# A change to a kernel

A Trainium2 kernel in raw Bass. Each change is traced through the code before it is run; then its result is given, and at the end why.

## The inputs

From the reference program:

~~~python
D_MODEL = 1024
BATCH = 1
SEQ = 1024
DEPTH = 2
CHUNK = 64
N_MIXERS = 3
HEAD_DIM = 64
ROPE_THETA = 10000.0
NORM_EPS = 1e-6
SWA_HEADS = D_MODEL // HEAD_DIM
SWA_KV_HEADS = SWA_HEADS // 8
SWA_GROUP = SWA_HEADS // SWA_KV_HEADS
SWA_WINDOW = 128
SWA_WINDOW_CHUNKS = SWA_WINDOW // CHUNK
SWA_KEYS = SWA_WINDOW_CHUNKS * CHUNK
SWA_Q_WIDTH = SWA_HEADS * HEAD_DIM
SWA_KV_WIDTH = SWA_KV_HEADS * HEAD_DIM
GMLP_BLOCK = 128
GMLP_WIDTH = 2 * D_MODEL
GMLP_GROUPS = 8
GMLP_GROUP_WIDTH = GMLP_WIDTH // GMLP_GROUPS
SB_HEADS = D_MODEL // HEAD_DIM
SB_BLOCK = 128
MLP_HIDDEN = 4 * D_MODEL
N_SWA_LAYERS = (DEPTH + N_MIXERS - 1) // N_MIXERS
N_GMLP_LAYERS = (DEPTH + N_MIXERS - 2) // N_MIXERS
N_SB_LAYERS = (DEPTH + N_MIXERS - 3) // N_MIXERS
MAX_POS_OFFSET = 4096
kernel_name = 'hybrid_chunk_causal_swa_gmlp_stickbreaking_trunk'
~~~

The reference program's inputs, by name, type and shape:

~~~text
x: float32 [1, 1024, 1024]
c: float32 [1, 1024]
positions: int32 [1, 1024]
norm1_gain: float32 [2, 1024]
norm2_gain: float32 [2, 1024]
mod_w: float32 [2, 1024, 6144]
mod_b: float32 [2, 6144]
swa_w_qkv: float32 [1, 1024, 1280]
swa_q_gain: float32 [1, 64]
swa_k_gain: float32 [1, 64]
swa_sinks: float32 [1, 16]
swa_w_o: float32 [1, 1024, 1024]
gmlp_w_uv: float32 [1, 1024, 4096]
gmlp_v_gain: float32 [1, 2048]
gmlp_w_s: float32 [1, 8, 128, 128]
gmlp_s_bias: float32 [1, 8, 128]
gmlp_w_o: float32 [1, 2048, 1024]
sb_w_qkv: float32 [0, 1024, 3072]
sb_w_o: float32 [0, 1024, 1024]
mlp_w1: float32 [2, 1024, 4096]
mlp_w2: float32 [2, 4096, 1024]
~~~

## The kernel

This version passes the check below. Parts that the changes do not touch are left out, as marked.

~~~python
import concourse.bass as bass
from concourse import mybir
from contextlib import ExitStack
D = 1024
S = 1024
P = 128
KC = D // P
HALF = 512
HEADS, KV, HD = 16, 2, 64
GROUP = HEADS // KV
CHUNK = 64
NCH = S // CHUNK
# ... lines 13 to 16 left out
VCH = GWIDTH // P
# ... lines 18 to 24 left out
LAG = 3
U_Q, U_K, U_V = 0, KC, KC + 1
U_WO = KC + 2
U_MLP = [U_WO + KC, 0]
U_GV = U_MLP[0] + 2 * KC * MLP_GROUPS
U_GU = U_GV + VCH
U_MLP[1] = U_GU + 2 * 2 * KC
# ... lines 32 to 38 stand in the diff
    X = mybir.AxisListType.X
    ctx = ExitStack()
    with ctx:
        def sb(name, shape, dt=f32, where=ctx):
            return where.enter_context(nc.sbuf_tensor(name, shape, dt))
        def sem(name):
            return ctx.enter_context(nc.semaphore(name))
        x = sb("x", [P, KC, S])
# ... lines 47 to 49 left out
        ident = sb("ident", [P, P])
        ones = sb("ones", [P, P])
        colt = sb("colt", [P, cols.shape[1]])
        mod = sb("mod", [P, PARTS, KC])
        amp = sb("amp", [P, 4, KC])
        cond = sb("cond", [P, 3, KC])
        vmean = sb("vmean", [P, KC, 2])
        vscale = sb("vscale", [P, 2, KC])
# ... lines 58 to 65 stand in the diff
            kf = sb("kf", [HD, KV, PAD + S], f32, attn)
            vt = sb("vt", [P, PAD + S], f32, attn)
            v_s = sb("v_s", [P, NCH, P], f32, attn)
# ... lines 69 to 74 stand in the diff
                ob = sb("ob", [P, 2, S], f32, rope)
            qf = sb("qf", [HD, 2, HALF], f32, attn)
            pr = sb("pr", [P, 2, 4, P + 1], f32, attn)
            pt = sb("pt", [P, 2, HALF], f32, attn)
            v_w = sb("v_w", [P, 2, P], f32, attn)
            small = sb("small", [P, 2, 4, 4], f32, attn)
        with ExitStack() as late:
            mod_late = sb("mod_late", [P, 2 * KC, S], where=late)
        with ExitStack() as gv:
            v_out = sb("v_out", [P, 2, S], f32, gv)
            v_stat = sb("v_stat", [P, KC, VCH, 6], f32, gv)
        hid_hi = sb("hid_hi", [P, KC, S], f32r)
        hid_lo = sb("hid_lo", [P, KC, S], f32r)
        with ExitStack() as gu:
            ws = sb("ws", [P, 4, P], f32, gu)
            bias = sb("bias", [P, 4, P], f32, gu)
            vf = sb("vf", [P, 2, KC, P], f32, gu)
            u_t = sb("u_t", [P, S], f32, gu)
        mod_acc = sb("mod_acc", [P, S])
        tmp = sb("tmp", [P, 2, S])
        mod_t = sb("mod_t", [P, 2, S])
        sumsq = mod_t[:, 1, :]
        pp = [ctx.enter_context(nc.psum_tensor(f"pp{i}", [P, S], f32)) for i in range(4)]
        ngain = lambda n: colt[:, KC * n:KC * n + KC]
        mod_b = lambda part: colt[:, 4 * KC + KC * part:4 * KC + KC * part + KC]
        o = 4 * KC + PARTS * KC
        qgain_a, qgain_b, kgain = (colt[:, o + i:o + i + 1] for i in range(3))
        inv_freq = colt[:, o + 3:o + 4]
        eps = colt[:, o + 4:o + 5]
        vgain0 = o + 5
        sink0 = vgain0 + VCH
        sel_q = colt[:, sink0 + 8:sink0 + 12]
        sel_k = colt[:, sink0 + 12:sink0 + 14]
        raw_in = [sem("raw_in0"), sem("raw_in1")]
        hi_done, lo_done = sem("hi_done"), sem("lo_done")
        gemm = sem("gemm")
# ... lines 111 to 118 stand in the diff
        mt_used = sem("mt_used")
        mf_used = sem("mf_used")
        mod_mm, mod_done = sem("mod_mm"), sem("mod_done")
        sq_done, ss_done = sem("sq_done"), sem("ss_done")
        half_mm, xa_done = sem("half_mm"), sem("xa_done")
        sqa_done, ssa_done = sem("sqa_done"), sem("ssa_done")
        ss_mm, sd_done, rs_done = sem("ss_mm"), sem("sd_done"), sem("rs_done")
        rb_done, bc_done = sem("rb_done"), sem("bc_done")
        t_done, nh_done, h_done = sem("t_done"), sem("nh_done"), sem("h_done")
# ... lines 128 to 152 left out
        def static(*v):
            return all(isinstance(i, int) for i in v)
        def split_count(n, half, k):
            return KC + 2 * KC * (n - 1) + KC * half + k + 1
        def squares(n):
            return (KC, 2 * KC, (2 + MLP_GROUPS) * KC, (4 + MLP_GROUPS) * KC)[n]
        def columns_of(half):
            return slice(HALF * half, HALF * half + HALF)
# ... lines 161 to 178 stand in the diff
            def save_q(j):
                sp.wait_ge(q_roped, j + 1)
                for i in range(4):
                    head = 4 * (j % 2) + i
                    for part, src in ((0, oa), (1, ob)):
                        sp.dma_start(q_dram[:, j // 2, 32 * part:32 * part + 32, head, :].rearrange("n d t -> d n t"),
                                     src[32 * i:32 * i + 32, j % 2, :].rearrange("d (n t) -> d n t", t=CHUNK)).then_inc(q_out, 16)
            with sp.Fori(1, 3) as pair:
# ... lines 187 to 195 left out
            def load_q(t, n, g):
                if not static(t) or t >= 2:
                    sp.wait_ge(sc_mm, t - 1)
                sp.dma_start(qf[:, g, :], q_dram[n, g]).then_inc(qf_in[g], 16)
            sp.wait_ge(q_out, 16 * 8 * 4)
            sp.wait_ge(k_roped, 2)
# ... lines 202 to 209 left out
            for n in range(KC):
                sp.wait_ge(evac[n % 2], (UNITS - KC + n) // 2 + 1)
                sp.dma_start(out[n], x[:, n, :]).then_inc(saved, 16)
            sp.wait_ge(saved, 16 * KC)
        @block.gpsimd
        def _(pool):
            def split_lo(pair, s):
                pool.wait_ge(hi_done, pair * 2 + (s + 1))
                nc.gpsimd.tensor_tensor(out=w_lo[:, s, :, :], in0=w_raw[:, s, :, :],
                                        in1=w_hi[:, s, :, :].bitcast(f32), op=ALU.subtract).then_inc(lo_done, 1)
# ... lines 220 to 225 left out
            def normalise(t, g):
                pool.wait_ge(p_sum, t + 1)
                nc.gpsimd.tensor_tensor(out=pr[:, g, :, 0:P], in0=pr[:, g, :, 0:P],
                                        in1=small[:, g, 3, :].unsqueeze(2).to_broadcast([P, 4, P]),
                                        op=ALU.mult).then_inc(p_norm, 1)
# ... lines 231 to 237 left out
        def _(act):
            def split_hi(pair, s):
                act.wait_ge(raw_in[s], pair * 16 + 16)
                if not static(pair) or pair:
                    act.wait_ge(gemm, pair * 2 + (s - 1))
                nc.scalar.activation(w_hi[:, s, :, :], w_raw[:, s, :, :], ACT.Copy).then_inc(hi_done, 1)
            def load_mod(q, slot):
                if not static(q) or q >= 2:
                    act.wait_ge(mt_used, q - 1)
                late = 0 if static(q) and q < RING_MLP else 2 * KC
                act.dma_start(mod_t[:, slot, :], mod_w[q + (2 * KC + late)]).then_inc(mt_in[slot], 16)
            def square(k, s):
                nc.scalar.activation(tmp[:, s, :], x[:, bass.ds(k, 1), :].rearrange("p a s -> p (a s)"),
                                     ACT.Square).then_inc(sq_done, 1)
            def deviations(n, half):
# ... lines 253 to 265 stand in the diff
                    nc.scalar.activation(tmp[:, s, columns_of(half)], x[:, KC - 2 + s, columns_of(half)],
                                         ACT.Square).then_inc(sq_done if half else sqa_done, 1)
                def high(k, s, half):
                    act.wait_ge(t_done, k + split_count(n, half, 0))
                    nc.scalar.activation(h_hi[:, bass.ds(k, 1), columns_of(half)].rearrange("p a s -> p (a s)"),
                                         tmp[:, s, columns_of(half)], ACT.Identity,
                                         bias=mod[:, 3 * n, bass.ds(k, 1)]).then_inc(nh_done, 1)
                square_half(0, 0)
                square_half(1, 0)
                deviations(n, 0)
# ... lines 276 to 282 stand in the diff
                split_hi(pair + 1, 1)
                square_half(1, 1)
                for k in range(4, 6):
                    high(k, k % 2, 0)
                deviations(n, 1)
                for k in range(6, KC):
                    high(k, k % 2, 0)
# ... lines 290 to 295 stand in the diff
                if k % 2 == 0:
                    act.wait_ge(x_ld[k // 2], 16)
                if k >= 2:
                    act.wait_ge(ss_done, k - 1)
                square(k, k % 2)
            act.wait_ge(const_in, 48)
            for half in range(2):
# ... lines 303 to 309 stand in the diff
                                     bias=eps, scale=1.0 / HD).then_inc(q_sd, 1)
                act.wait_ge(q_rc, j + 1)
                spread = tmp[:, 1, :].rearrange("p (b r h d) -> p b r h d", b=KC, h=heads, d=HD // 2)
                for r in range(4 // heads):
                    ins = nc.scalar.activation(spread[:, :, r, :, :],
                                               inv[:, 0:heads * KC].rearrange("p (b h) -> p b h", h=heads)
                                               .unsqueeze(3).to_broadcast([P, KC, heads, HD // 2]), ACT.Copy)
                ins.then_inc(q_rb, 1)
            load_mod(0, 0)
            load_mod(1, 1)
            for j in range(4):
# ... lines 321 to 325 left out
                nc.scalar.activation(qa[:, slot, :], pp[0][:, :], ACT.Copy).then_inc(evac[0], 1)
# ... lines 327 to 335 left out
                nc.scalar.activation(tmp[:, 0, :], qa[:, slot, :], ACT.Square).then_inc(q_sq, 1)
                act.wait_ge(evac[1], j + 1)
                nc.scalar.activation(tmp[:, 1, :], qb[:, slot, :], ACT.Square).then_inc(q_sq, 1)
                load_mod(4 * j + 3, 1) if j == 0 else load_mod(4 * j + 2, 0)
                if j == 0:
                    act.wait_ge(angle, 1)
                    nc.scalar.activation(cos[:, :], cos[:, :], ACT.Sin).then_inc(trig, 1)
                    nc.scalar.activation(sin[:, :], sin[:, :], ACT.Sin).then_inc(trig, 1)
# ... lines 344 to 348 left out
            nc.scalar.activation(qa[:, 0, :], pp[0][:, :], ACT.Copy).then_inc(evac[0], 1)
            act.wait_ge(q_roped, 4)
            act.wait_ge(evac[0], U_K // 2 + 1)
            nc.scalar.activation(tmp[:, 0, :], qa[:, 0, :], ACT.Square).then_inc(q_sq, 1)
# ... lines 353 to 355 left out
            act.dma_start(qb[0:64, 0, :], qa[64:128, 0, :]).then_inc(k_swap, 16)
            act.dma_start(qb[64:128, 0, :], qa[0:64, 0, :]).then_inc(k_swap, 16)
# ... lines 358 to 360 left out
            for j in range(4):
                act.wait_ge(v_tr, j + 1)
                nc.scalar.activation(v_s[:, 4 * j:4 * j + 4, :],
                                     pp[3][:, 0:HALF].rearrange("p (n c) -> p n c", n=4), ACT.Copy).then_inc(v_cp, 1)
            act.wait_ge(k_roped, 2)
            for g in range(KV):
                for part in range(2):
                    act.dma_start(kf[32 * part:32 * part + 32, g, PAD:],
                                  oa[64 * part + 32 * g:64 * part + 32 * g + 32, 0, :]).then_inc(kf_in, 16)
            def probs_copy(t, g):
# ... lines 371 to 373 left out
                nc.scalar.activation(pt[:, g, :], pp[1][:, HALF * g:HALF * g + HALF], ACT.Copy).then_inc(p_cp, 1)
# ... lines 375 to 415 left out
            for part in range(2):
                act.dma_start(mod_late[:, KC * part:KC * part + KC, :],
                              mod_w[4 * KC + KC * part:4 * KC + KC * part + KC].rearrange("q p s -> p q s")).then_inc(late_in[part], 16)
            residual(U_WO // 2, count=3)
            closing(U_WO // 2 + 3, 1)
            def mlp(layer):
                pair0 = U_MLP[layer] // 2
                c0 = KC * MLP_GROUPS * layer
                def group(g, last=False):
                    with act.Fori(0, 4) as i:
                        for s in range(2):
# ... lines 427 to 433 left out
                            nc.scalar.activation(tmp[:, s, :], pp[s][:, :], ACT.Relu).then_inc(relu, 1)
                            split_hi(pair + 1, s)
                            act.wait_ge(evac[s], pair + 1)
                            nc.scalar.activation(hid_hi[:, bass.ds(i * 2 + s, 1), :].rearrange("p a s -> p (a s)"),
                                                 tmp[:, s, :], ACT.Copy).then_inc(hd_hi, 1)
# ... lines 439 to 450 left out
            def v_unit(i, s):
# ... lines 452 to 457 left out
                nc.scalar.activation(tmp[:, s, :], pp[s][:, :], ACT.Gelu).then_inc(evac[s], 1)
            def v_copy(c, s, before):
# ... lines 460 to 464 left out
                act.dma_start(v_dram[c], v_out[:, s, :]).then_inc(v_saved[s], 16)
# ... lines 466 to 479 left out
            nc.scalar.activation(vscale[:, 0, :], vmean[:, :, 1], ACT.Sqrt, bias=eps).then_inc(v_sd, 1)
# ... lines 481 to 483 left out
            for kb in range(2):
                act.wait_ge(ss_done, kb * KC + (2 + MLP_GROUPS) * KC)
                groups = bass.ds(kb * 4, 4)
                act.dma_start(ws[0:64, :, :], ws_in[groups, 0:64, :].rearrange("g j i -> j g i")).then_inc(ws_ld, 16)
                act.dma_start(ws[64:128, :, 64:128],
                              ws_in[groups, 64:128, 64:128].rearrange("g j i -> j g i")).then_inc(ws_ld, 16)
                act.dma_start(bias[:, :, :], bias_in[groups].rearrange("g p i -> p g i")).then_inc(ws_ld, 16)
                with act.Fori(0, 4) as i:
                    for s in range(2):
# ... lines 493 to 495 left out
                        act.dma_start(vf[:, s, :, :], v_dram[c].rearrange("p (b f) -> p b f", b=KC)).then_inc(vf_in[s], 16)
# ... lines 497 to 507 left out
        def _(dve):
            chain = [0]
            def own(ins):
                chain[0] += 1
                ins.then_inc(dv, 1)
                dve.wait_ge(dv, chain[0])
            V = nc.vector
            def add_square(idx, s, first=False):
                dve.wait_ge(sq_done, idx + 1)
                dve.wait_ge(ss_done, idx) if not static(idx) or idx else None
                V.tensor_tensor(out=sumsq, in0=sumsq, in1=tmp[:, s, :], op=ALU.add).then_inc(ss_done, 1)
            def scale_add(tile, k, counter):
                V.scalar_tensor_tensor(out=mod_acc[:, :], in0=tile, scalar=cond[:, 2, bass.ds(k, 1)],
                                       in1=mod_acc[:, :], op0=ALU.mult, op1=ALU.add).then_inc(counter, 1)
            def mod_step(q, k, slot, loads):
                dve.wait_ge(mt_in[slot], loads * 16)
                if not static(q) or q:
# ... lines 525 to 531 stand in the diff
                V.memset(mod_acc[:, :], 0.0).then_inc(acc_zero, 1)
                dve.wait_ge(acc_zero, part)
            def deviations(n, half):
                dve.wait_ge(sd_done, 2 * n + half + 1)
                own(V.reciprocal(inv[:, 4 * half:4 * half + 4], root[:, 4 * half:4 * half + 4]))
                V.tensor_tensor(out=mod_t[:, 0, columns_of(half)].rearrange("p (b m) -> p b m", m=P),
                                in0=ident[:, :].unsqueeze(1).to_broadcast([P, 4, P]),
# ... lines 539 to 570 stand in the diff
                    xn = x[:, KC - 2 + s, columns_of(half)]
                    V.scalar_tensor_tensor(out=xn, in0=pp[s][:, columns_of(half)], scalar=mod[:, gate, KC - 2 + s:KC - 1 + s],
                                           in1=xn, op0=ALU.mult, op1=ALU.add).then_inc(evac[s] if half else xa_done, 1)
                def add_half(s, half):
                    before = squares(n) - 2
                    dve.wait_ge(*((sq_done, before + s + 1) if half else (sqa_done, 2 * n - 1 + s)))
                    dve.wait_ge(*((ssa_done, 2 * n - 1) if s and not half else (ss_done, before + s * half)))
                    V.tensor_tensor(out=sumsq[:, columns_of(half)], in0=sumsq[:, columns_of(half)],
                                    in1=tmp[:, s, columns_of(half)], op=ALU.add).then_inc(ss_done if half else ssa_done, 1)
                def scaled(k, s, half):
                    if not static(k) or k >= 2:
                        dve.wait_ge(h_done, k + (split_count(n, half, 0) - 2))
                    V.scalar_tensor_tensor(out=tmp[:, s, columns_of(half)],
                                           in0=x[:, bass.ds(k, 1), columns_of(half)].rearrange("p a s -> p (a s)"),
                                           scalar=amp[:, n, bass.ds(k, 1)], in1=pp[2][:, columns_of(half)],
                                           op0=ALU.mult, op1=ALU.mult).then_inc(t_done, 1)
                def low(k, s, half):
                    dve.wait_ge(nh_done, k + split_count(n, half, 0))
                    h_k = h_hi[:, bass.ds(k, 1), columns_of(half)].rearrange("p a s -> p (a s)")
                    V.scalar_tensor_tensor(out=h_lo[:, bass.ds(k, 1), columns_of(half)].rearrange("p a s -> p (a s)"),
                                           in0=tmp[:, s, columns_of(half)], scalar=mod[:, 3 * n, bass.ds(k, 1)],
                                           in1=h_k.bitcast(f32), op0=ALU.add, op1=ALU.subtract).then_inc(h_done, 1)
# ... lines 593 to 599 left out
                dve.wait_ge(bc_done, 2 * n + 1)
# ... lines 601 to 604 left out
                for k in range(KC):
                    low(k, k % 2, 0)
                    if k + 2 < KC:
                        scaled(k + 2, k % 2, 0)
                    for step in between.get(k, ()):
                        step()
                dve.wait_ge(bc_done, 2 * n + 2)
                scaled(0, 0, 1)
                scaled(1, 1, 1)
                with dve.Fori(0, KC // 2 - 1) as i:
                    for s in range(2):
                        low(i * 2 + s, s, 1)
                        scaled(i * 2 + (s + 2), s, 1)
                low(KC - 2, 0, 1)
                low(KC - 1, 1, 1)
            V.memset(vscale[:, 0, :], 0.0).then_inc(hid, 1)
            V.memset(vscale[:, 1, :], 0.0).then_inc(hid, 1)
            own(V.memset(sumsq, 0.0))
# ... lines 623 to 655 stand in the diff
            own(V.tensor_scalar(cos[:, :], sin[:, :], 1.0 / TWO_PI, MAGIC, ALU.mult, ALU.add))
            own(V.tensor_scalar(cos[:, :], cos[:, :], MAGIC, None, ALU.subtract))
            for part in (TWO_PI_1, TWO_PI_2, TWO_PI_3):
                own(V.scalar_tensor_tensor(out=sin[:, :], in0=cos[:, :], scalar=-part, in1=sin[:, :],
                                           op0=ALU.mult, op1=ALU.add))
            own(V.tensor_scalar(sin[:, :], sin[:, :], -PI, PI, ALU.max, ALU.min))
            own(V.scalar_tensor_tensor(out=cos[:, :], in0=sin[:, :], scalar=-1.0, in1=sin[:, :],
                                       op0=ALU.mult, op1=ALU.max))
            V.tensor_scalar(cos[:, :], cos[:, :], -1.0, PI / 2, ALU.mult, ALU.add).then_inc(angle, 1)
# ... lines 665 to 674 left out
            for j in range(4):
# ... lines 676 to 680 left out
                V.tensor_tensor(out=tmp[:, 0, :], in0=tmp[:, 0, :], in1=tmp[:, 1, :], op=ALU.add).then_inc(q_sum, 1)
# ... lines 682 to 685 left out
                V.tensor_tensor(out=tmp[:, 0, :], in0=cos[:, :], in1=pp[2][:, :], op=ALU.mult).then_inc(q_cs, 1)
                V.tensor_tensor(out=tmp[:, 1, :], in0=sin[:, :], in1=pp[2][:, :], op=ALU.mult).then_inc(q_cs, 1)
# ... lines 688 to 698 left out
                V.tensor_tensor(out=ob[:, slot, :], in0=qb[:, slot, :], in1=qa[:, slot, :], op=ALU.add).then_inc(q_roped, 1)
                mods(1)
            head_reciprocals(4, KV)
            V.scalar_tensor_tensor(out=qa[:, 0, :], in0=qa[:, 0, :], scalar=kgain, in1=pp[2][:, :],
                                   op0=ALU.mult, op1=ALU.mult).then_inc(k_normed, 1)
# ... lines 704 to 708 left out
            for r, op in ((slice(0, 64), ALU.subtract), (slice(64, 128), ALU.add)):
                V.tensor_tensor(out=oa[r, 0, :], in0=tmp[r, 0, :], in1=tmp[r, 1, :], op=op).then_inc(k_roped, 1)
            mod_part(3)
            def sums(t, g):
# ... lines 713 to 715 left out
                V.tensor_reduce(out=small[:, g, 2, :], in_=pr[:, g, :, :], axis=X, op=ALU.add).then_inc(p_tot, 1)
                dve.wait_ge(p_tot, t + 1)
                V.reciprocal(small[:, g, 3, :], small[:, g, 2, :]).then_inc(p_sum, 1)
            def maxima(t, g):
# ... lines 720 to 733 left out
                V.tensor_tensor(out=pr[:, g, :, lo:P], in0=sc[:, :, lo:],
                                in1=small[:, g, 1, :].unsqueeze(2).to_broadcast([P, 4, P - lo]),
                                op=ALU.subtract).then_inc(p_sub, 1)
            def out_low(t, n, g):
# ... lines 738 to 740 left out
                V.tensor_tensor(out=h_lo[rows, :, cs],
                                in0=pp[2][rows, HALF * g:HALF * g + HALF].rearrange("p (h t) -> p h t", t=CHUNK),
                                in1=h_hi[rows, :, cs].bitcast(f32), op=ALU.subtract).then_inc(o_lo, 1)
# ... lines 744 to 759 left out
            def residual(pair0, n0, gate, first=0, count=4, late=None, zeroed=None):
                with dve.Fori(first, first + count) as i:
                    for s in range(2):
                        if late is not None:
                            tiles = KC // (2 * count)
                            for r in range(tiles):
                                k = (i - first) * (2 * tiles) + (tiles * s + r)
                                dve.wait_ge(mf_used, k + (2 * KC + KC * late))
# ... lines 768 to 770 left out
                        V.scalar_tensor_tensor(out=xn, in0=pp[s][:, :], scalar=mod[:, gate, bass.ds(i * 2 + s, 1)],
                                               in1=xn, op0=ALU.mult, op1=ALU.add).then_inc(evac[s], 1)
# ... lines 773 to 781 left out
            def mlp(layer):
                pair0 = U_MLP[layer] // 2
                c0 = KC * MLP_GROUPS * layer
                def group(g, last=False):
                    with dve.Fori(0, 4) as i:
                        for s in range(2):
# ... lines 788 to 791 left out
                            V.scalar_tensor_tensor(out=tmp[:, s, :], in0=pp[s][:, :], scalar=0.0, in1=tmp[:, s, :],
                                                   op0=ALU.max, op1=ALU.mult).then_inc(evac[s], 1)
                            dve.wait_ge(hd_hi, c + (c0 + 1))
                            V.tensor_tensor(out=hid_lo[:, bass.ds(i * 2 + s, 1), :].rearrange("p a s -> p (a s)"),
                                            in0=tmp[:, s, :],
                                            in1=hid_hi[:, bass.ds(i * 2 + s, 1), :].rearrange("p a s -> p (a s)").bitcast(f32),
                                            op=ALU.subtract).then_inc(hid, 1)
# ... lines 799 to 810 left out
            for half in range(2):
                with dve.Fori(4 * half, 4 * half + 4) as i:
                    for s in range(2):
# ... lines 814 to 816 left out
                        for b in range(KC):
                            ins = V.bn_stats(v_stat[:, b, bass.ds(c, 1), :].rearrange("p a s -> p (a s)"),
                                             pp[2][:, P * b:P * b + P])
                        ins.then_inc(v_stats, 1)
                mod_part(10 + half)
            dve.wait_ge(v_stats, VCH)
            for b in range(KC):
                ins = V.bn_aggr(vmean[:, b, :], v_stat[:, b, :, :].rearrange("p c s -> p (c s)"))
            ins.then_inc(v_aggr, 1)
            dve.wait_ge(v_sd, 1)
            own(V.reciprocal(vscale[:, 0, :], vscale[:, 0, :]))
            V.scalar_tensor_tensor(out=vscale[:, 1, :], in0=vmean[:, :, 0], scalar=-1.0, in1=vscale[:, 0, :],
                                   op0=ALU.mult, op1=ALU.mult).then_inc(v_sc, 1)
            dve.wait_ge(v_sc, 1)
            V.memset(ws[64:128, :, 0:64], 0.0).then_inc(wsz, 1)
            for kb in range(2):
                with dve.Fori(0, 4) as i:
                    for s in range(2):
# ... lines 835 to 837 left out
                        for b in range(KC):
                            ins = V.tensor_scalar(vf[:, s, b, :], vf[:, s, b, :], vscale[:, 0, b:b + 1],
                                                  vscale[:, 1, b:b + 1], ALU.mult, ALU.add)
                        ins.then_inc(vn, 1)
                        mixed = pp[2][:, :].rearrange("p (b t) -> p b t", b=KC)
                        dve.wait_ge(sp_mm, c + 1)
                        V.scalar_tensor_tensor(out=mixed, in0=mixed, scalar=colt[:, bass.ds(c + vgain0, 1)],
                                               in1=bias[:, bass.ds(i, 1), :].to_broadcast([P, KC, P]),
                                               op0=ALU.mult, op1=ALU.add).then_inc(s_gain, 1)
                        dve.wait_ge(s_gain, c + 1)
                        dve.wait_ge(evac[s], pair + 1)
                        V.tensor_tensor(out=pp[2][:, :], in0=pp[2][:, :], in1=u_t[:, :], op=ALU.mult).then_inc(t_mul, 1)
                        dve.wait_ge(t_hi, c + 1)
                        V.tensor_tensor(out=hid_lo[:, bass.ds(i * 2 + s, 1), :].rearrange("p a s -> p (a s)"),
                                        in0=pp[2][:, :],
                                        in1=hid_hi[:, bass.ds(i * 2 + s, 1), :].rearrange("p a s -> p (a s)").bitcast(f32),
                                        op=ALU.subtract).then_inc(hid, 1)
# ... lines 855 to 860 left out
        def _(pe):
            T = nc.tensor
            def ready(pair, s):
                pe.wait_ge(lo_done, pair * 2 + (s + 1))
                if not static(pair) or pair:
                    pe.wait_ge(evac[s], pair)
            def products(s, k, hi, lo, halves=(0, 1)):
                for w, parts in ((w_hi, (hi, lo)), (w_lo, (hi,))):
                    for r in parts:
                        for half in halves:
                            cs = columns_of(half)
                            last = T.matmul(pp[s][:, cs], w[:, s, k, :], r[:, k, cs],
                                            start=(k == 0 and w is w_hi and r is hi),
                                            stop=(k == KC - 1 and w is w_lo))
                return last
            def unit(pair, s, hi, lo, chunk_ready=None, hooks=None):
                ready(pair, s)
                for k in range(KC):
                    if chunk_ready:
                        pe.wait_ge(chunk_ready[0], chunk_ready[1] + k)
                    last = products(s, k, hi, lo)
# ... lines 882 to 892 stand in the diff
                            last.then_inc(gemm, 1)
                    if k >= LAG:
                        last = products(1, k - LAG, h_hi, h_lo)
                last.then_inc(gemm, 1)
            def closing_pair(pair, hi, lo, n, columns=None):
                for half in range(2):
                    for s in range(2):
                        if half == 0:
                            ready(pair, s)
                        for k in range(KC):
                            last = products(s, k, hi, lo, (half,))
# ... lines 904 to 909 left out
                        last.then_inc(gemm if half else half_mm, 1)
            def opening_pair(pair, n):
                ready(pair, 0)
                for half in range(2):
                    for k in range(KC + LAG):
                        if half == 0 and k == LAG:
                            ready(pair, 1)
                        if k < KC:
                            pe.wait_ge(h_done, split_count(n, half, k))
                            last = products(0, k, h_hi, h_lo, (half,))
                            if half and k == KC - 1:
                                last.then_inc(gemm, 1)
                        if k >= LAG:
                            last = products(1, k - LAG, h_hi, h_lo, (half,))
# ... lines 924 to 927 left out
                last.then_inc(gemm, 1)
            def mod_columns(part, counter, count, acc=None, place=HALF):
                pe.wait_ge(counter, count)
                acc = mod_acc[:, :] if acc is None else acc
                for k in range(KC):
                    last = T.matmul(pp[3][:, place + k:place + k + 1], acc[:, P * k:P * k + P], ones[:, 0:1],
                                    start=True, stop=True)
                last.then_inc(mod_mm, 1)
            def token_sums(heads, select, counter):
                for b in range(KC):
                    last = T.matmul(pp[2][:, heads * b:heads * b + heads], tmp[:, 0, P * b:P * b + P], select,
                                    start=True, stop=True)
                last.then_inc(counter, 1)
            def spread(counter):
                for b in range(KC):
                    last = T.matmul(pp[2][:, P * b:P * b + P], tmp[:, 1, P * b:P * b + P], ident[:, :],
                                    start=True, stop=True)
                last.then_inc(counter, 1)
            def token_squares(n, half):
                pe.wait_ge(*((ss_done, squares(n)) if half or not n else (ssa_done, 2 * n)))
                for b in range(4):
                    last = T.matmul(pp[2][:, HALF * half + b:HALF * half + b + 1],
                                    sumsq[:, HALF * half + P * b:HALF * half + P * b + P], ones[:, 0:1],
                                    start=True, stop=True)
                last.then_inc(ss_mm, 1)
            def spread_norm(n, half):
                pe.wait_ge(rb_done, 2 * n + half + 1)
                T.matmul(pp[2][:, columns_of(half)], ones[:, :], mod_t[:, 0, columns_of(half)],
                         start=True, stop=True).then_inc(bc_done, 1)
# ... lines 957 to 966 stand in the diff
                else:
                    pe.wait_ge(q_sum, j + 1)
                if j:
                    pe.wait_ge(q_cs, 2 * j)
                token_sums(*((KV, sel_k) if j == 4 else (4, sel_q)), q_ss)
# ... lines 972 to 978 stand in the diff
                if j == 1:
                    mod_columns(2, mt_used, KC)
            unit(4, 0, h_hi, h_lo, hooks={3: lambda: head_squares(3), 6: lambda: head_spread(3)})
            unit(4, 1, h_hi, h_lo, hooks={4: lambda: head_squares(4), 7: lambda: head_spread(4)})
            pe.wait_ge(evac[1], U_V // 2 + 1)
            pe.wait_ge(pads, 2)
            for j in range(4):
                if j:
                    pe.wait_ge(v_cp, j)
                for r in range(4):
                    n = 4 * j + r
                    last = T.transpose(pp[3][:, P * r:P * r + P], vt[:, CHUNK * n:CHUNK * n + P], ident[:, :])
                last.then_inc(v_tr, 1)
            mod_columns(3, mt_used, 2 * KC)
            def scores(t, n, g):
# ... lines 994 to 996 left out
                for r in range(4):
                    last = T.matmul(pp[0][:, HALF * g + P * r:HALF * g + P * r + P], qf[:, g, P * r:P * r + P],
                                    kf[:, g, bass.ds(n * CHUNK, P)], start=True, stop=True)
                last.then_inc(sc_mm, 1)
            def turn(t, g):
# ... lines 1002 to 1004 left out
                for r in range(4):
                    last = T.transpose(pp[1][:, HALF * g + P * r:HALF * g + P * r + P], pr[:, g, r, 0:P], ident[:, :])
                last.then_inc(p_tr, 1)
# ... lines 1008 to 1072 left out
            def v_turn(c, s, pair):
# ... lines 1074 to 1076 left out
                for b in range(KC):
                    last = T.transpose(pp[2][:, P * b:P * b + P], tmp[:, s, P * b:P * b + P], ident[:, :])
                last.then_inc(vtr_mm, 1)
# ... lines 1080 to 1099 left out
            def blend(c, s, kb, i):
# ... lines 1101 to 1103 left out
                for b in range(KC):
                    last = T.matmul(pp[2][:, P * b:P * b + P], vf[:, s, b, :],
                                    ws[:, bass.ds(i, 1), :].rearrange("p a t -> p (a t)"), start=True, stop=True)
                last.then_inc(sp_mm, 1)
# ... lines 1108 to 1114 left out
def kernel(x, c, positions, norm1_gain, norm2_gain, mod_w, mod_b, swa_w_qkv, swa_q_gain, swa_k_gain,
# ... lines 1116 to 1144 left out
    half = np.concatenate([f["qg"][0][:HD // 2]] * 4), np.concatenate([f["qg"][0][HD // 2:]] * 4)
    kgain = np.concatenate([f["kg"][0][:HD // 2]] * 2 + [f["kg"][0][HD // 2:]] * 2)
    freq = (10000.0 ** (-np.arange(0, HD, 2) / HD)).astype(np.float32)
    sinks = np.repeat(f["sinks"][0].reshape(KV * 4, 2).T, CHUNK, axis=0)
    cols = np.concatenate(
        [columns(g) for g in (f["n1"][0], f["n2"][0], f["n1"][1], f["n2"][1])]
        + [columns(f["mb"].reshape(-1))]
        + [a[:, None] for a in (half[0], half[1], kgain, np.tile(freq, 4), np.full(P, EPS, np.float32))]
        + [columns(f["vg"][0]), sinks, (np.arange(P)[:, None] // 32 == np.arange(4)).astype(np.float32),
           (np.arange(P)[:, None] // 32 % 2 == np.arange(KV)).astype(np.float32)], axis=1)
    mats = np.stack([np.eye(P), np.ones((P, P))], axis=1).astype(np.float32)
    arrays = {
        "x_in": f["x"][0].T.reshape(KC, P, S).transpose(1, 0, 2),
# ... lines 1158 to 1163 stand in the diff
        "ws_in": f["ws"][0].transpose(0, 2, 1),
        "bias_in": np.broadcast_to(f["sb"][0][:, None, :], (KC, P, P)),
    }
    arrays = {k: np.ascontiguousarray(v) for k, v in arrays.items()}
    nc = bacc.Bacc("TRN2", target_bir_lowering=False, num_devices=1)
    dram = {k: nc.dram_tensor(k, a.shape, mybir.dt.from_np(a.dtype), kind="ExternalInput").ap() for k, a in arrays.items()}
    q_dram = nc.dram_tensor("q_dram", (NCH, KV, HD, GROUP, CHUNK), mybir.dt.float32, kind="Internal").ap()
    v_dram = nc.dram_tensor("v_dram", (VCH, P, S), mybir.dt.float32, kind="Internal").ap()
    out = nc.dram_tensor("out", (KC, P, S), mybir.dt.float32, kind="ExternalOutput").ap()
    build(nc, q_dram=q_dram, v_dram=v_dram, out=out, **dram)
    got = run_bass_kernel_spmd(nc, [arrays], core_ids=[0]).results[0]["out"]
    return np.ascontiguousarray(got.reshape(D, S).T)[None]
~~~

## The check

Each version is built for the chip and then run in the instruction-level simulator with its race detector on. The run must end, and the outputs must be finite and agree with the reference within bounds. A version can fail by a data race, a semaphore race, a deadlock, NaN or inf, wrong values, a read of memory that it has not written, or a refusal by the build. The simulator fills memory that was never written with NaN and refuses most reads of bytes that still belong to an earlier tile. The race detector takes semaphore waits and drains, with what follows from them, as order. Queue order serves between TensorE's matmuls and transposes, except in the row-tile case below; on another engine it does not order a compute instruction's write after an earlier compute instruction's read, whatever the distance. It also counts as data races, when nothing orders them, two engines on one PSUM bank and 32-partition quadrant, reads included; two matmuls from different row tiles of one tiling mode into one bank and quadrant; and two Pool instructions in which different Q7 cores both read or both write the same 16 partitions, the cores being counted from each operand's start partition. A wait on an engine's compute instruction covers its earlier compute instructions. Most reads of SBUF or PSUM bytes last written under another tensor's name are refused, padding included.

## Change 1, to the kernel above

~~~diff
--- before.py
+++ after.py
@@ -32,7 +32,7 @@
 UNITS = U_MLP[1] + 2 * KC * MLP_GROUPS
 SHIFT1, SCALE1, GATE1, SHIFT2, SCALE2, GATE2 = range(6)
 PARTS = 12
-def build(nc, x_in, c_in, pos_in, weights, mod_w, cols, mats, ws_in, bias_in, q_dram, v_dram, out):
+def build(nc, x_in, c_in, pos_in, weights, mod_w, mod_c, cols, mats, ws_in, bias_in, q_dram, v_dram, out):
     f32, f32r, i32 = mybir.dt.float32, mybir.dt.float32r, mybir.dt.int32
     ALU = mybir.AluOpType
     ACT = mybir.ActivationFunctionType
@@ -58,8 +58,6 @@
         root = sb("root", [P, 4 * KC])
         inv = sb("inv", [P, 4 * KC])
         sink8 = sb("sink8", [P, 2 * 4])
-        with ExitStack() as first:
-            mod_first = sb("mod_first", [P, 2 * KC, S], where=first)
         h_hi = sb("h_hi", [P, KC, S], f32r)
         h_lo = sb("h_lo", [P, KC, S], f32r)
         with ExitStack() as attn:
@@ -69,6 +67,8 @@
             with ExitStack() as rope:
                 cos = sb("cos", [P, S], f32, rope)
                 sin = sb("sin", [P, S], f32, rope)
+                with ExitStack() as first:
+                    mod_first = sb("mod_first", [P, 4, 2, KC, P], f32, first)
                 qa = sb("qa", [P, 2, S], f32, rope)
                 qb = sb("qb", [P, 2, S], f32, rope)
                 oa = sb("oa", [P, 2, S], f32, rope)
@@ -111,8 +111,9 @@
         evac = [sem("evac0"), sem("evac1")]
         c_ld, const_in = sem("c_ld"), sem("const_in")
         x_ld = [sem(f"x_ld{i}") for i in range(4)]
-        mf_in = [sem(f"mf_in{i}") for i in range(2 * KC)]
-        pos_s = sem("pos_s")
+        mf_in = [sem(f"mf_in{i}") for i in range(4)]
+        sh_acc, gv_shift, gv_scale = sem("sh_acc"), sem("gv_shift"), sem("gv_scale")
+        pos_s, cond_done = sem("pos_s"), sem("cond_done")
         dv = sem("dv")
         cexp, angle, trig = sem("cexp"), sem("angle"), sem("trig")
         mt_in = [sem("mt_in0"), sem("mt_in1")]
@@ -161,18 +162,16 @@
         block = ctx.enter_context(nc.Block())
         @block.sync
         def _(sp):
-            sp.dma_start(cond[:, 0, :], c_in).then_inc(c_ld, 16)
-            sp.dma_start(colt[:, :], cols).then_inc(const_in, 16)
-            sp.dma_start(ones[:, :], mats[:, 1, :]).then_inc(const_in, 16)
-            sp.dma_start(ident[:, :], mats[:, 0, :]).then_inc(const_in, 16)
-            sp.dma_start(qa[:, 0, :].bitcast(i32), pos_in).then_inc(pos_s, 16)
             for i in range(4):
                 sp.dma_start(x[:, 2 * i:2 * i + 2, :], x_in[:, 2 * i:2 * i + 2, :]).then_inc(x_ld[i], 16)
-            for q in range(2 * KC):
-                if q == KC:
+            for k in range(KC):
+                if k == 3:
                     for s in range(2):
                         sp.dma_start(w_raw[:, s, :, :], weights[s]).then_inc(raw_in[s], 16)
-                sp.dma_start(mod_first[:, q, :], mod_w[q]).then_inc(mf_in[q], 16)
+                if k >= 4:
+                    sp.wait_ge(sh_acc, k - 3)
+                    sp.wait_ge(gv_scale, k - 3)
+                sp.dma_start(mod_first[:, k % 4, :, :, :], mod_c[k]).then_inc(mf_in[k % 4], 16)
             def load_block(pair, s):
                 sp.wait_ge(lo_done, pair * 2 + (s - 1))
                 sp.dma_start(w_raw[:, s, :, :], weights[pair * 2 + s]).then_inc(raw_in[s], 16)
@@ -253,13 +252,11 @@
                 act.wait_ge(ss_mm, 2 * n + half + 1)
                 nc.scalar.activation(root[:, 4 * half:4 * half + 4], pp[2][:, HALF * half:HALF * half + 4], ACT.Sqrt,
                                      bias=eps, scale=1.0 / D).then_inc(sd_done, 1)
-            def norm(n):
-                act.wait_ge(mod_done, 3 * n + 2)
-                with act.Fori(0, KC // 2) as i:
-                    for s in range(2):
-                        act.wait_ge(t_done, i * 2 + (KC * n + s + 1))
-                        nc.scalar.activation(h_hi[:, bass.ds(i * 2 + s, 1), :].rearrange("p a s -> p (a s)"), tmp[:, s, :],
-                                             ACT.Identity, bias=mod[:, 3 * n, bass.ds(i * 2 + s, 1)]).then_inc(nh_done, 1)
+            def first_norm():
+                for k in range(KC):
+                    act.wait_ge(t_done, k + 1)
+                    nc.scalar.activation(h_hi[:, k, :], tmp[:, k % 2, :], ACT.Identity,
+                                         bias=mod[:, SHIFT1, k:k + 1]).then_inc(nh_done, 1)
             def closing(pair, n):
                 def square_half(s, half):
                     act.wait_ge(*((evac[s], pair + 1) if half else (xa_done, 2 * n - 1 + s)))
@@ -276,7 +273,7 @@
                 square_half(0, 1)
                 act.wait_ge(gemm, pair * 2 + 1)
                 split_hi(pair + 1, 0)
-                act.wait_ge(mod_done, 3 * n + 2)
+                act.wait_ge(mod_done, 3 * n)
                 for k in range(4):
                     high(k, k % 2, 0)
                 act.wait_ge(gemm, pair * 2 + 2)
@@ -290,6 +287,11 @@
                 with act.Fori(0, KC // 2) as i:
                     for s in range(2):
                         high(i * 2 + s, s, 1)
+            act.dma_start(cond[:, 0, :], c_in).then_inc(c_ld, 16)
+            act.dma_start(colt[:, :], cols).then_inc(const_in, 16)
+            act.dma_start(ones[:, :], mats[:, 1, :]).then_inc(const_in, 16)
+            act.dma_start(ident[:, :], mats[:, 0, :]).then_inc(const_in, 16)
+            act.dma_start(sin[:, :].bitcast(i32), pos_in).then_inc(pos_s, 16)
             act.wait_ge(c_ld, 16)
             nc.scalar.activation(cond[:, 1, :], cond[:, 0, :], ACT.Exp, scale=-1.0).then_inc(cexp, 1)
             for k in range(KC):
@@ -303,7 +305,7 @@
                 deviations(0, half)
             split_hi(0, 0)
             split_hi(0, 1)
-            norm(0)
+            first_norm()
             def head_roots(j, heads):
                 act.wait_ge(q_ss, j + 1)
                 nc.scalar.activation(root[:, 0:heads * KC], pp[2][:, 0:heads * KC], ACT.Sqrt,
@@ -525,7 +527,7 @@
                     dve.wait_ge(mt_used, q)
                 scale_add(mod_t[:, slot, :], k, mt_used)
             def mod_part(part):
-                dve.wait_ge(mod_mm, part + 1)
+                dve.wait_ge(mod_mm, part - 1)
                 V.tensor_tensor(out=mod[:, bass.ds(part, 1), :].rearrange("p a k -> p (a k)"),
                                 in0=pp[3][:, HALF:HALF + KC], in1=colt[:, bass.ds(part * KC + 4 * KC, KC)],
                                 op=ALU.add).then_inc(mod_done, 1)
@@ -539,32 +541,48 @@
                                 in1=inv[:, 4 * half:4 * half + 4].unsqueeze(2).to_broadcast([P, 4, P]),
                                 op=ALU.mult).then_inc(rb_done, 1)
             def gains(n):
-                dve.wait_ge(mod_done, 3 * n + 2)
+                dve.wait_ge(mod_done, 3 * n)
                 own(V.scalar_tensor_tensor(out=amp[:, n, :], in0=mod[:, 3 * n + 1, :], scalar=1.0,
                                            in1=ngain(n), op0=ALU.add, op1=ALU.mult))
-            def norm(n):
-                gains(n)
-                dve.wait_ge(bc_done, 2)
-                def scaled(k, s):
-                    if not static(k) or k >= 2:
-                        dve.wait_ge(h_done, k + (KC * n - 1))
-                    V.scalar_tensor_tensor(out=tmp[:, s, :], in0=x[:, bass.ds(k, 1), :].rearrange("p a s -> p (a s)"),
-                                           scalar=amp[:, n, bass.ds(k, 1)], in1=pp[2][:, :],
-                                           op0=ALU.mult, op1=ALU.mult).then_inc(t_done, 1)
-                def low(k, s):
-                    dve.wait_ge(nh_done, k + (KC * n + 1))
-                    V.scalar_tensor_tensor(out=h_lo[:, bass.ds(k, 1), :].rearrange("p a s -> p (a s)"),
-                                           in0=tmp[:, s, :], scalar=mod[:, 3 * n, bass.ds(k, 1)],
-                                           in1=h_hi[:, bass.ds(k, 1), :].rearrange("p a s -> p (a s)").bitcast(f32),
-                                           op0=ALU.add, op1=ALU.subtract).then_inc(h_done, 1)
-                scaled(0, 0)
-                scaled(1, 1)
-                with dve.Fori(0, KC // 2 - 1) as i:
-                    for s in range(2):
-                        low(i * 2 + s, s)
-                        scaled(i * 2 + (s + 2), s)
-                low(KC - 2, 0)
-                low(KC - 1, 1)
+            def shift_rows(k):
+                dve.wait_ge(mf_in[k % 4], 16 * (k // 4) + 16)
+                acc = mod_acc[:, P * k:P * k + P]
+                own(V.tensor_scalar(acc, mod_first[:, k % 4, 0, 0, :], cond[:, 2, 0:1], None, ALU.mult))
+                for c in range(1, KC):
+                    ins = V.scalar_tensor_tensor(out=acc, in0=mod_first[:, k % 4, 0, c, :], scalar=cond[:, 2, c:c + 1],
+                                                 in1=acc, op0=ALU.mult, op1=ALU.add)
+                    if c < KC - 1:
+                        own(ins)
+                ins.then_inc(sh_acc, 1)
+            def first_norm():
+                def modulation(k):
+                    place = HALF * (k % 2)
+                    dve.wait_ge(gv_scale, k + 1)
+                    dve.wait_ge(gv_shift, k + 1)
+                    V.tensor_scalar(mod[:, SHIFT1, k:k + 1], pp[3][:, place:place + 1], mod_b(SHIFT1)[:, k:k + 1], None,
+                                    ALU.add).then_inc(mf_used, 1)
+                    V.tensor_scalar(amp[:, 0, k:k + 1], pp[3][:, place + 1:place + 2], mod[:, SCALE1, k:k + 1],
+                                    ngain(0)[:, k:k + 1], ALU.add, ALU.mult).then_inc(mf_used, 1)
+                    dve.wait_ge(mf_used, 2 * k + 2)
+                def scaled(k):
+                    if k >= 2:
+                        dve.wait_ge(h_done, k - 1)
+                    V.scalar_tensor_tensor(out=tmp[:, k % 2, :], in0=x[:, k, :], scalar=amp[:, 0, k:k + 1],
+                                           in1=pp[2][:, :], op0=ALU.mult, op1=ALU.mult).then_inc(t_done, 1)
+                def low(k):
+                    dve.wait_ge(nh_done, k + 1)
+                    V.scalar_tensor_tensor(out=h_lo[:, k, :], in0=tmp[:, k % 2, :], scalar=mod[:, SHIFT1, k:k + 1],
+                                           in1=h_hi[:, k, :].bitcast(f32), op0=ALU.add, op1=ALU.subtract).then_inc(h_done, 1)
+                for k in range(KC):
+                    modulation(k)
+                    if k == 0:
+                        dve.wait_ge(bc_done, 2)
+                    scaled(k)
+                    if k + 2 < KC:
+                        shift_rows(k + 2)
+                    if k:
+                        low(k - 1)
+                low(KC - 1)
             def closing(pair, n, gate):
                 def residual_half(s, half):
                     dve.wait_ge(*((gemm, pair * 2 + s + 1) if half else (half_mm, 2 * n - 1 + s)))
@@ -623,33 +641,20 @@
             dve.wait_ge(cexp, 1)
             own(V.tensor_scalar(cond[:, 1, :], cond[:, 1, :], 1.0, None, ALU.add))
             own(V.reciprocal(cond[:, 1, :], cond[:, 1, :]))
-            own(V.tensor_tensor(out=cond[:, 2, :], in0=cond[:, 0, :], in1=cond[:, 1, :], op=ALU.mult))
+            V.tensor_tensor(out=cond[:, 2, :], in0=cond[:, 0, :], in1=cond[:, 1, :], op=ALU.mult).then_inc(cond_done, 1)
+            dve.wait_ge(cond_done, 1)
             dve.wait_ge(const_in, 48)
             V.tensor_scalar(sink8[:, :], colt[:, sink0:sink0 + 2 * 4], 8.0, None, ALU.mult).then_inc(sink8_done, 1)
+            own(V.tensor_scalar(mod[:, SCALE1, :], mod_b(SCALE1), 1.0, None, ALU.add))
             dve.wait_ge(pos_s, 16)
-            own(V.tensor_copy(cos[:, :], qa[:, 0, :].bitcast(i32)))
+            own(V.tensor_copy(cos[:, :], sin[:, :].bitcast(i32)))
             for k in range(KC):
                 add_square(k, k % 2)
-            for part in range(2):
-                acc = mod_acc[:, :] if part == 0 else tmp[:, 0, :]
-                for k in range(KC):
-                    q = part * KC + k
-                    dve.wait_ge(mf_in[q], 16)
-                    if q:
-                        dve.wait_ge(mf_used, q)
-                    if k == 0:
-                        V.tensor_scalar(acc, mod_first[:, q, :], cond[:, 2, 0:1], None, ALU.mult).then_inc(mf_used, 1)
-                    else:
-                        V.scalar_tensor_tensor(out=acc, in0=mod_first[:, q, :], scalar=cond[:, 2, k:k + 1],
-                                               in1=acc, op0=ALU.mult, op1=ALU.add).then_inc(mf_used, 1)
-                if part == 0:
-                    for half in range(2):
-                        deviations(0, half)
-            for part in range(2):
-                dve.wait_ge(mod_mm, part + 1)
-                V.tensor_tensor(out=mod[:, part, :], in0=pp[3][:, HALF * (1 - part):HALF * (1 - part) + KC],
-                                in1=mod_b(part), op=ALU.add).then_inc(mod_done, 1)
-            norm(0)
+            shift_rows(0)
+            for half in range(2):
+                deviations(0, half)
+            shift_rows(1)
+            first_norm()
             V.memset(mod_acc[:, :], 0.0).then_inc(acc_zero, 1)
             dve.wait_ge(acc_zero, 1)
             own(V.tensor_scalar(sin[:, :], cos[:, :], inv_freq, None, ALU.mult))
@@ -882,11 +887,25 @@
                     if hooks and k in hooks:
                         hooks[k]()
                 last.then_inc(gemm, 1)
-            def normed_pair(pair):
-                ready(pair, 0)
-                ready(pair, 1)
+            def modulation(k):
+                place = HALF * (k % 2)
+                pe.wait_ge(mf_in[k % 4], 16 * (k // 4) + 16)
+                if k >= 2:
+                    pe.wait_ge(mf_used, 2 * k - 2)
+                for c in range(KC):
+                    last = T.matmul(pp[3][:, place + 1:place + 2], mod_first[:, k % 4, 1, c, :], cond[:, 2, c:c + 1],
+                                    start=c == 0, stop=c == KC - 1)
+                last.then_inc(gv_scale, 1)
+                pe.wait_ge(sh_acc, k + 1)
+                T.matmul(pp[3][:, place:place + 1], mod_acc[:, P * k:P * k + P], ones[:, 0:1],
+                         start=True, stop=True).then_inc(gv_shift, 1)
+            def first_pair():
+                ready(0, 0)
+                ready(0, 1)
                 for k in range(KC + LAG):
                     if k < KC:
+                        if k + 2 < KC:
+                            modulation(k + 2)
                         pe.wait_ge(h_done, k + 1)
                         last = products(0, k, h_hi, h_lo)
                         if k == KC - 1:
@@ -957,10 +976,11 @@
             pe.wait_ge(const_in, 48)
             for half in range(2):
                 token_squares(0, half)
-            mod_columns(0, mf_used, KC)
+            pe.wait_ge(cond_done, 1)
+            modulation(0)
             for half in range(2):
                 spread_norm(0, half)
-            mod_columns(1, mf_used, 2 * KC, tmp[:, 0, :], 0)
+            modulation(1)
             def head_squares(j):
                 if j == 4:
                     pe.wait_ge(q_sq, 9)
@@ -972,7 +992,7 @@
             def head_spread(j):
                 pe.wait_ge(q_rb, j + 1)
                 spread(q_bc)
-            normed_pair(0)
+            first_pair()
             for j in range(3):
                 unit(1 + j, 0, h_hi, h_lo, hooks={3: lambda: head_squares(j), 6: lambda: head_spread(j)})
                 unit(1 + j, 1, h_hi, h_lo)
@@ -1158,6 +1178,7 @@
         "c_in": columns(f["c"][0]),
         "pos_in": np.broadcast_to(f["positions"][0], (P, S)),
         "weights": np.concatenate(order),
+        "mod_c": f["mw"][0, :, :2 * D].reshape(KC, P, 2, KC, P).transpose(3, 1, 2, 0, 4),
         "mod_w": f["mw"].reshape(2, KC, P, 6, D).transpose(0, 3, 1, 2, 4).reshape(PARTS * KC, P, D),
         "cols": cols,
         "mats": mats,
~~~

### Trace

1. The diff in order.
 - `build` takes `mod_c`.
 - `mod_first` moves from the h_hi/h_lo region to just after `sin`, with shape [P,4,2,KC,P].
 - `mf_in` shrinks to 4 semaphores. `sh_acc`, `gv_shift`, `gv_scale` and `cond_done` are new.
 - SP loads x, then eight `mod_c[k]` into slots k%4, with the weights at k==3.
 - ACT's `norm` becomes `first_norm`, and its `mod_done` waits become 3n. ACT issues the c, const and pos loads, pos into `sin`.
 - DVE: `mod_part` waits part-1, `gains` waits 3n, and `shift_rows` and the new `first_norm` appear. `cond_done` is posted and `mod[:, SCALE1]` is seeded with b+1.
 - PE: `modulation(k)` uses pp[3], and `first_pair` replaces `normed_pair`.
 - Host: the `mod_c` array is added.

2. Space and aliasing. `mod_first` holds 4·2·8·128·4 = 32768 B. It lies over qa, qb, oa and ob, which are 8192 B each. The old tensor took 65536 B, the same as h_hi plus h_lo, so no peak grows. Can qa be written while `mod_first` is still read? ACT's first copy drains pp[0] of a q unit. The first `gemm` increment needs `h_done` ≥ 8, and DVE's low(7) follows shift_rows(7). PE's modulation(7) is issued at k=5, ahead of that matmul, and a wait on it covers earlier ones. The other three tensors are written later. The exact waits are in left-out lines, but the data in pp[0] cannot exist earlier.

3. `sin` as landing place. The DMA writes `sin[:, :].bitcast(i32)`. DVE waits `pos_s` 16 and copies to cos under `own`. The next write of sin, `own(V.tensor_scalar(sin...cos...inv_freq))`, follows that wait. The name matches and both orders hold.

4. Slot reuse in `mod_first`. Slots 0..3 load freely. For k=4, SP waits `sh_acc` ≥ 1 and `gv_scale` ≥ 1. The first means DVE's last shift instruction on chunk 0 completed, its earlier ones being `own`ed. The second means the eight scale matmuls on chunk 0 completed. k=7 waits 4 and 4. Could the second +16 meet a wait for 16? Both readers passed their waits on `mf_in[k%4]` before posting the counts SP awaits, so the increments are ordered. The second trip waits 32.

5. Deadlock, run by hand.
 - PE does token_squares, then modulation(0), needing mf_in[0] 16 and sh_acc 1. DVE runs shift_rows(0) before deviations, so this is met. spread_norm needs rb_done, which comes from deviations. modulation(1) needs sh_acc 2, from shift_rows(1).
 - DVE k=0: gv counts of 1, scaled(0), shift_rows(2). k=1: scaled(1), shift_rows(3), low(0), giving h_done 1.
 - PE k=0: modulation(2) needs mf_used ≥ 2 and sh_acc ≥ 3, both available, then h_done 1. PE k=1: modulation(3) needs mf_used ≥ 4 and sh_acc ≥ 4.
 - DVE k=2: waits gv counts of 3, which are present. scaled(2) needs h_done 1. shift_rows(4) needs load 4, whose conditions (1,1) hold. low(1) gives h_done 2.
 - Middle, k=4: PE's modulation(6) follows h_done 4, which DVE's k=4 trip supplies through low(3). It needs sh_acc 7, from shift_rows(6) on that same trip before low(3).
 - Last: modulation(7) at PE k=5 needs mf_used 12 (DVE's modulation(5)) and sh_acc 8 (shift_rows(7) at DVE k=5). Load 7 needs 4 and 4, long met.
 - `ready(0, 0)` and `ready(0, 1)` precede modulation(2). They need Pool after ACT's split_hi, which needs raw_in. SP issues those weights at k==3, before its first wait. No cycle forms.

6. PSUM in pp[3]. The place is 0 for even k (first bank) and 512 for odd k (second bank). DVE reads columns place and place+1 after both gv counts reach k+1. PE rewrites that bank for k+2 only after mf_used ≥ 2k+2, which is after both DVE reads. Meanwhile PE works in the other bank. Does the shift matmul's `start=True` harm the scale column? The scale group is already closed. By the Trainium skill's PSUM page such a start clears bits over the bank, not data, so column place+1 keeps its sum.

7. DVE hazards on its own queue. In `shift_rows`, c=0..6 are `own`ed, so each accumulate reads finished data. The last posts sh_acc, and PE alone reads it. The later memset of mod_acc follows DVE's wait on gv_shift 8, ordering both that write and PE's read. In modulation, the shift and amp writes finish before `dve.wait_ge(mf_used, 2 * k + 2)`, so scaled(k) sees amp.

8. tmp. scaled(0) and scaled(1) overwrite tiles read by add_square(6) and (7). Is the read at 7 waited on? PE waits ss_done 8, ACT waits ss_mm, and DVE's deviations wait sd_done, so it is covered transitively. For k ≥ 2, h_done ≥ k-1 means low(k-2) finished, and low had waited ACT's read through nh_done. scaled(7) waits 6.

9. ACT reads `mod[:, SHIFT1, k:k+1]` after t_done k+1. That product comes after the mf_used wait, so the column is complete. h_hi no longer aliases a DMA buffer. mod_t slot 0 is reloaded after ACT has seen t_done 8, which follows bc_done 2.

10. Counters carried onward. mf_used ends at 16, matching the later base `2 * KC`. mod_mm loses two increments, so part 2 waits 1 and part 3 waits 2. mod_done also loses two: for n=1, parts 2,3,4 give 3; for n=2, parts 2..7 give 6; for n=3, parts 2..10 give 9. acc_zero starts at 1 and the part-2 memset makes 2. t_done, nh_done and h_done each end at 8, the base of `split_count`. Left-out lines show no other use that can be judged.

11. Values. `mod_c` reshapes to (c, p, part, k, j) and transposes to (k, p, part, c, j). DVE sums c with cond[p,c] and PE sums p against ones, giving the shift at k·128+j. The scale matmuls sum p and c directly with cond as the moving column. amp = (scale + (b+1))·gain, the same as `gains`, and `mod[:, SCALE1]` has no other printed reader needing b alone. The seed is `own`ed after const_in 48.

12. Operands and first writers. The PE operands are fp32 [P,P] and [P,1], with output in PSUM. DVE takes one PSUM tensor and SBUF scalars. PE waits cond_done before cond and const_in 48 before ones. const_in still receives 3·16 and c_ld 16, both posted before ACT waits.

13. Nothing fails on the printed lines. The riskiest new access is PE's rewrite of a pp[3] bank that DVE reads for chunk k-2. It is closed by `pe.wait_ge(mf_used, 2 * k - 2)`. The forecast is a pass.

Verdict before the run: it passes the check (chance of passing: 88 in 100).

### Result

The version passed the check.

## Why change 1 passed

A near version failed with a data race:

~~~text
PsumBankConflict: PSUM bank conflict (core 0): DVE READ(pp3) and the earlier PE WRITE(pp3) both use PSUM bank 6, partitions 0-31, and nothing orders them: the earlier instruction is PE instruction #28 and engine DVE is only synchronized with PE instructions through #17.
Prior Instruction I-4404 :  PE Matmult wait:S[sh_acc]>=2 out=[dt.float32@pp3_set+1:[[1024, 128], [1, 1]]] in=[dt.float32@ones_set:[[128, 128], [1, 1]], dt.float32@mod_acc_set+128:[[1024, 128], [1, 128]]] start_tensor_calc=True stop_tensor_calc=True tile_size=(128, 128) tile_position=(0, 0)  update:S[gv_shift]++1
[cut]
~~~

From that version to this one (the hunks that bear on the fault; 4 others are left out):

~~~diff
--- before.py
+++ after.py
@@ -557,9 +557,10 @@
             def first_norm():
                 def modulation(k):
+                    place = HALF * (k % 2)
+                    dve.wait_ge(gv_scale, k + 1)
                     dve.wait_ge(gv_shift, k + 1)
-                    V.tensor_scalar(mod[:, SHIFT1, k:k + 1], pp[3][:, k:k + 1], mod_b(SHIFT1)[:, k:k + 1], None,
+                    V.tensor_scalar(mod[:, SHIFT1, k:k + 1], pp[3][:, place:place + 1], mod_b(SHIFT1)[:, k:k + 1], None,
                                     ALU.add).then_inc(mf_used, 1)
-                    dve.wait_ge(gv_scale, k + 1)
-                    V.tensor_scalar(amp[:, 0, k:k + 1], pp[3][:, HALF + k:HALF + k + 1], mod[:, SCALE1, k:k + 1],
+                    V.tensor_scalar(amp[:, 0, k:k + 1], pp[3][:, place + 1:place + 2], mod[:, SCALE1, k:k + 1],
                                     ngain(0)[:, k:k + 1], ALU.add, ALU.mult).then_inc(mf_used, 1)
                     dve.wait_ge(mf_used, 2 * k + 2)
@@ -889,11 +889,14 @@
                 last.then_inc(gemm, 1)
             def modulation(k):
+                place = HALF * (k % 2)
                 pe.wait_ge(mf_in[k % 4], 16 * (k // 4) + 16)
+                if k >= 2:
+                    pe.wait_ge(mf_used, 2 * k - 2)
                 for c in range(KC):
-                    last = T.matmul(pp[3][:, HALF + k:HALF + k + 1], mod_first[:, k % 4, 1, c, :], cond[:, 2, c:c + 1],
+                    last = T.matmul(pp[3][:, place + 1:place + 2], mod_first[:, k % 4, 1, c, :], cond[:, 2, c:c + 1],
                                     start=c == 0, stop=c == KC - 1)
                 last.then_inc(gv_scale, 1)
                 pe.wait_ge(sh_acc, k + 1)
-                T.matmul(pp[3][:, k:k + 1], mod_acc[:, P * k:P * k + P], ones[:, 0:1],
+                T.matmul(pp[3][:, place:place + 1], mod_acc[:, P * k:P * k + P], ones[:, 0:1],
                          start=True, stop=True).then_inc(gv_shift, 1)
             def first_pair():
~~~

The weakest place is DVE's read of a modulation result in `pp[3]` while PE already computes the next chunk. The near version put every shift in one bank, `pp[3][:, k:k + 1]`. Its message names PE's matmul `out=...pp3_set+1`, awaiting `sh_acc>=2`: chunk 1's shift, PE #28. The reader is likely DVE's shift read for chunk 0, in bank 6. Recounting PE: eight token-square matmuls plus nine for `modulation(0)` make #17; two spreads and nine for `modulation(1)` make #28. So `dve.wait_ge(gv_shift, k + 1)` covered only #17. Different columns do not help: the check and the skill's PSUM page both guard bank and 32-partition quadrant.

Here `place = HALF * (k % 2)` sends chunk 1 to bank 7. Chunk 2 returns to bank 6 only after `pe.wait_ge(mf_used, 2 * k - 2)`, value 2, posted by DVE's two reads of chunk 0. Shift and scale of one chunk now share a bank, and DVE awaits both `gv_scale` and `gv_shift` before either read. The `gv_shift` wait is the one that matters, because the shift matmul comes after the scale matmuls and a wait on it covers them; a read behind `gv_scale` alone could meet the shift's write. Parity separates neighbouring chunks and `mf_used` separates chunks two apart.

On a chip. No chip run of this version is shown, and a pass in the simulator leaves that open.

The trace in hindsight. Step 6 decided it: alternate banks, both counts before the reads, and `mf_used ≥ 2k+2` before chunk k+2. Step 13 names only the `mf_used` wait; the near version's pair, chunks 0 and 1, is separated by the parity that step 6 also states. Step 5's trips recount correctly: `modulation(2)` needs 2, `modulation(6)` needs 10 and `modulation(7)` needs 12, each supplied by DVE's chunk two earlier. Step 2 rested partly on left-out lines for the first writes of qb, oa and ob, and step 10 for other uses of the counters. The pass settles those doubts for the simulator only.

To carry over. When a change pipelines small matmul results that another engine reads, list the PSUM bank of each result in flight, and for every pair sharing a bank and quadrant find the wait that orders PE's next write after the read, or the read after that write, whatever the columns.
